# A change to a kernel

A Trainium2 kernel in raw Bass. Each change is traced through the code before it is run; then its result is given, and at the end why.

## The inputs

From the reference program:

~~~python
D_MODEL = 1024
BATCH = 1
SEQ = 2048
DEPTH = 1
DEC_BATCH = 8
DEC_SEQ = 1
PAST_LEN = 4096
PAGE_SIZE = 128
HEAD_DIM = 64
Q_BLOCK = 128
EPS = 1e-6
NEG_INF = -1e30
SCALE = HEAD_DIM ** -0.5
F32 = jnp.float32
A_WINDOWS = (128, 512, 2048)
A_DILATIONS = (1, 4, 16)
A_HPG = 2
A_HEADS = A_HPG * len(A_WINDOWS)
A_WIDTH = A_HEADS * HEAD_DIM
B_HEADS = 4
B_WIDTH = B_HEADS * HEAD_DIM
FGATE_BIAS0 = 8.0
C_HEADS = 6
C_INNER = C_HEADS * HEAD_DIM
C_GROUPS = 2
C_STATE = 128
C_CONV = 4
C_CONV_DIM = C_INNER + 2 * C_GROUPS * C_STATE
C_CHUNK = 128
MIX_WIDTH = A_WIDTH + B_WIDTH + C_INNER
D_FF = 2816
FFN_CONV = 3
REL_BUCKETS = 32
REL_MAX_DIST = 2048
IN_SIZES = (A_WIDTH, A_WIDTH, A_WIDTH, B_WIDTH, B_WIDTH, B_WIDTH, B_HEADS, C_INNER, C_CONV_DIM, C_HEADS)
IN_COLS = sum(IN_SIZES)
IN_SPLITS = tuple(int(s) for s in np.cumsum(IN_SIZES)[:-1])
kernel_name = "hybrid_dilated_fox_ssd_decoder_step"
~~~

The reference program's inputs, by name, type and shape:

~~~text
x_prompt: float32 [1, 2048, 1024]
x_sample: float32 [8, 1, 1024]
cache_win0: float32 [1, 8, 128, 2, 2, 64]
cache_win1: float32 [1, 8, 512, 2, 2, 64]
cache_win2: float32 [1, 8, 2048, 2, 2, 64]
cache_fox_kv: float32 [1, 320, 128, 2, 4, 64]
cache_fox_logf: float32 [1, 320, 128, 4]
state_ssm: float32 [1, 8, 6, 64, 128]
state_ssm_conv: float32 [1, 8, 3, 896]
state_ffn_conv: float32 [1, 8, 2, 2816]
page_table: int32 [8, 32]
rel_bias: float32 [32, 6]
ln_mix_w: float32 [1, 1024]
w_in: float32 [1, 1024, 3210]
fox_fgate_b: float32 [1, 4]
ssm_conv_w: float32 [1, 4, 896]
ssm_conv_b: float32 [1, 896]
ssm_dt_bias: float32 [1, 6]
ssm_A_log: float32 [1, 6]
ssm_D: float32 [1, 6]
ssm_norm_w: float32 [1, 384]
w_out: float32 [1, 1024, 1024]
ln_ffn_w: float32 [1, 1024]
w_up: float32 [1, 1024, 5632]
ffn_conv_w: float32 [1, 3, 2816]
ffn_conv_b: float32 [1, 2816]
w_down: float32 [1, 2816, 1024]
final_norm_w: float32 [1024]
~~~

## The kernel

This version passes the check below. Parts that the changes do not touch are left out, as marked.

~~~python
from contextlib import ExitStack, contextmanager
import numpy as np
import concourse.bass as bass
from concourse import mybir
F32 = mybir.dt.float32
F32R = mybir.dt.float32r
BF16 = mybir.dt.bfloat16
I32 = mybir.dt.int32
ALU = mybir.AluOpType
ACT = mybir.ActivationFunctionType
AX = mybir.AxisListType
P = 128
D_MODEL = 1024
KT = D_MODEL // P
SEQ = 2048
DEC = 8
TILES = SEQ // P
ALL_TILES = TILES + 1
# ... lines 19 to 27 left out
GROUPS = len(WINDOWS)
A_WIDTH = 384
B_HEADS = 4
B_WIDTH = B_HEADS * HD
C_HEADS = 6
C_INNER = C_HEADS * HD
C_GROUPS = 2
C_STATE = 128
C_CONV = 4
CONV_DIM = C_INNER + 2 * C_GROUPS * C_STATE
D_FF = 2816
FF_TILES = D_FF // P
# ... lines 40 to 42 left out
BQ = 3 * A_WIDTH
BK, BV, FL = BQ + B_WIDTH, BQ + 2 * B_WIDTH, BQ + 3 * B_WIDTH
COLS_A = FL + B_HEADS
CZ, CX, CDT = 0, C_INNER, C_INNER + CONV_DIM
COLS_B = CDT + C_HEADS
# ... lines 48 to 51 left out
        self.sem, self.base, self.n = sem, 0, 0
# ... lines 53 to 55 left out
    def link(self, eng, ins):
        self.mark(ins)
        eng.wait_ge(self.sem, self.base + self.n)
# ... lines 59 to 79 left out
def bcast(ap_tensor, offset, dims, parts=P):
    return bass.AP(tensor=ap_tensor, offset=offset, ap=[[0, parts]] + dims)
class Beside:
    def __init__(self, steps):
        self.steps = steps
        self.next_slot = next(steps, None)
    def until(self, slot):
# ... lines 87 to 93 stand in the diff
        def sem(name):
            return ctx.enter_context(nc.semaphore(f"fp_{name}"))
        H, AUG = self.H, self.AUG
# ... lines 97 to 100 left out
        self.k_aug = sb("k_aug", [P, TILES, H, AUG], F32R)
        self.pattern = sb("pattern", [H * AUG, H])
        self.fold = sb("fold", [P, HD])
# ... lines 104 to 110 stand in the diff
        self.rest = sb("rest", [P, DEC, H, PAGES])
        self.page_sum = sb("page_sum", [P, 2, H])
        (self.consts_landed, self.q_landed, self.k_landed, self.v_landed, self.table_landed, self.lf_ready, self.cum_mm,
         self.aug_ready, self.fixed, self.patterned, self.zeroed, self.lf_turned, self.lfT_ready, self.page_sums_ready,
# ... lines 115 to 118 left out
    def load(self, sp, pa, consts_d, table_d):
        def head(col):
            return pa[P:, col:col + HD].rearrange("(t p) e -> p t e", p=P)
        sp.dma_start(self.consts[:], consts_d).then_inc(self.consts_landed, 16)
        sp.dma_start(self.q_tok[:], head(BQ)).then_inc(self.q_landed, 16)
        sp.dma_start(self.k_tok[:], head(BK)).then_inc(self.k_landed, 16)
# ... lines 125 to 131 stand in the diff
        self.lf_row = lf_row.rearrange("p (k c) -> p k c", k=2)
        self.lfT = lfT.rearrange("p (k c) -> p k c", k=2)
# ... lines 134 to 140 left out
        H, consts = self.H, self.consts
# ... lines 142 to 164 left out
        H = self.H
# ... lines 166 to 180 left out
    def rates(self, v, gates):
        H, AUG, consts = self.H, self.AUG, self.consts
# ... lines 183 to 185 left out
        v.tensor_tensor(self.fold[:], consts[:, IDENT, 0:HD], consts[:, IDENT, HD:P], ALU.add)
        steps = consts[0:H * AUG, IDENT, 0:H * AUG].rearrange("p (h a) -> p h a", a=AUG)
# ... lines 188 to 195 stand in the diff
        n = TILES * self.H
        pe.wait_ge(self.lf_ready, 1)
# ... lines 198 to 200 left out
    def augment(self, v, dve, sums):
        n, H = TILES * self.H, self.H
# ... lines 203 to 208 left out
        dve.link(v, v.scalar_tensor_tensor(out=total[:], in0=inside, scalar=-1.0, in1=total[:],
                                           op0=ALU.mult, op1=ALU.subtract))
        dve.link(v, v.tensor_copy(k_aug[:, :, :, 0], total[:]))
        v.tensor_tensor(k_aug[:, :, :, 1], total[:], k_aug[:, :, :, 0].bitcast(F32), ALU.subtract)
        v.memset(k_aug[:, :, :, 2:4].bitcast(F32), 1.0).then_inc(self.aug_ready, 1)
# ... lines 214 to 219 stand in the diff
    NBLK = len(blocks)
    size = [4 * (q + 1) for _, q in blocks]
    first = [sum(size[:b]) for b in range(NBLK + 1)]
    SLOTS = first[NBLK]
    GROUP, PROBS = 4, 6
# ... lines 225 to 242 stand in the diff
    for b in range(NBLK):
        for i in range(size[b]):
            z_uses += parts_at.get((b, i), [])
# ... lines 246 to 252 left out
    part_no = {z: n + 1 for n, z in enumerate(parts)}
    low_no = {z: n + 1 for n, z in enumerate(lows)}
    F = B_WIDTH
    QUART = 4
    HALF = PAGES // 2
    QUARTS = HALF // QUART
# ... lines 259 to 263 left out
    def part_slot(a, step):
        return 5 + 9 * a + step
    with ExitStack() as ctx:
        def sb(name, shape, dt=F32):
            return ctx.enter_context(nc.sbuf_tensor(f"fp_{name}", shape, dt))
        def ps(name, shape):
            return ctx.enter_context(nc.psum_tensor(f"fp_{name}", shape, F32))
        def sem(name):
            return ctx.enter_context(nc.semaphore(f"fp_{name}"))
        consts, ident_b, mask_b, k_aug, pattern = (inputs.consts, inputs.ident_b, inputs.mask_b, inputs.k_aug,
                                                   inputs.pattern)
        q_tok, k_tok, v_tok, q_more, m_tok, table = (inputs.q_tok, inputs.k_tok, inputs.v_tok, inputs.q_more,
# ... lines 276 to 288 stand in the diff
        o_tok = sb("o_tok", [P, 4, HD])
        rest, rest_read = inputs.rest, inputs.rest_read
# ... lines 291 to 297 stand in the diff
        s_dec = sb("s_dec", [P, 2, H, HALF])
        p_dec = sb("p_dec", [P, 2, H, HALF])
# ... lines 300 to 308 left out
        den_dec = sb("den_dec", [P, DEC, H])
        o_heads = sb("o_heads", [P, DEC, F])
# ... lines 311 to 317 stand in the diff
        z_ps = ps("z", [P, QB])
        e_ps = ps("e", [P, QB])
        e_o, e_top, e_m = e_ps[:, 0:F], e_ps[:, F:F + P], e_ps[:, F + P:F + P + H]
        consts_landed, q_landed, k_landed, v_landed = (inputs.consts_landed, inputs.q_landed, inputs.k_landed,
                                                       inputs.v_landed)
        aug_ready, fixed = inputs.aug_ready, inputs.fixed
        k_zeroed, aug_spread, m_set = sem("k_zeroed"), sem("aug_spread"), sem("m_set")
        part_turned = sem("part_turned")
        part_hi = sem("part_hi")
        part_lo = sem("part_lo")
        scored = sem("scored")
        maxed = sem("maxed")
        m_ready = sem("m_ready")
        m_turned = sem("m_turned")
        m_rows = sem("m_rows")
# ... lines 333 to 335 left out
        summed = sem("summed")
        scale_in = sem("scale_in")
# ... lines 338 to 342 left out
        table_landed, own_landed, mask_set = inputs.table_landed, sem("own_landed"), sem("mask_set")
# ... lines 344 to 349 stand in the diff
            "top_ready", "md_ready", "p_in", "p_ready", "own_ready", "o_done", "o_read"))
# ... lines 351 to 362 left out
        @block.sync
# ... lines 364 to 370 stand in the diff
            for c in range(COLS):
                sp.dma_start(mask4[32 * c:32 * c + H], consts_d[0:H, IDENT, 0:H]).then_inc(own_landed, 16)
            sp.wait_ge(logf_stored, 32)
            sp.dma_start(logf[:].rearrange("p b h -> p (b h)"), bcast(logf_s_d.tensor, 0, [[1, DEC * H]])
                         ).then_inc(own_landed, 16)
# ... lines 376 to 385 left out
            def store(b):
                h, q = blocks[b]
# ... lines 388 to 393 stand in the diff
            for b, (h, q) in enumerate(blocks):
                for i in range(size[b]):
                    slot = first[b] + i
                    if i == min(5, size[b] - 1) and b > 0:
                        store(b - 1)
                    for g in range(H - 1):
# ... lines 400 to 414 stand in the diff
                        fetched += 1
            assert fetched == NQ
            store(NBLK - 1)
# ... lines 418 to 421 left out
            for k in range(2):
                sp.wait_ge(stored[k], 16 * (NBLK // 2))
            sp.wait_ge(out_stored, 16 * COLS)
# ... lines 425 to 439 stand in the diff
                for a in range(PARTS):
                    at = slot - part_slot(a, 0)
                    if at in range(0, 2 * QUARTS, 2):
                        product(a, at // 2)
        def decode_vector(v):
# ... lines 445 to 449 left out
            v.wait_ge(own_landed, 16 * (4 + COLS))
# ... lines 451 to 455 left out
            v.wait_ge(own_mult, 1)
# ... lines 457 to 459 left out
            def gather(a, k):
                n = a * QUARTS + k
                v.wait_ge(multiplied, n + 1)
                v.reduce_sum(s_dec[:, a % 2, :, QUART * k:QUART * k + QUART].rearrange("p h g -> p g h"),
                             prod[:, n % 2].rearrange("p g (h e) -> p g h e", e=HD), AX.X).then_inc(reduced, 1)
            def maximum(a):
                b, x = divmod(a, 2)
                v.wait_ge(reduced, (a + 1) * QUARTS)
                dve.link(v, v.scalar_tensor_tensor(out=s_dec[:, x], in0=s_dec[:, x], scalar=SCALE,
                                                   in1=rest[:, b, :, x * HALF:(x + 1) * HALF],
                                                   op0=ALU.mult, op1=ALU.add))
                v.reduce_max(top_dec[:, x], s_dec[:, x], AX.X).then_inc(top_ready, 1)
# ... lines 472 to 475 left out
            def shifted(a):
# ... lines 477 to 480 left out
                if a >= 2:
                    v.wait_ge(freed, (a - 1) * QUARTS)
                v.tensor_tensor(extra[:, x], before, m_dec[:, x], ALU.subtract)
                v.tensor_tensor(p_dec[:, x], s_dec[:, x], m_dec[:, x].unsqueeze(2).to_broadcast([P, H, HALF]),
                                ALU.subtract).then_inc(p_in, 1)
# ... lines 486 to 533 left out
        def decode_scalar(act):
            for a in range(PARTS):
# ... lines 536 to 538 left out
                act.activation(extra[:, a % 2], extra[:, a % 2], ACT.Exp).then_inc(p_ready, 1)
# ... lines 540 to 574 left out
        def _(pool):
            for k in range(2):
                pool.memset(k_more[0:HD, k].bitcast(F32), 0.0).then_inc(k_zeroed, 1)
            pool.memset(nothing[:], 0.0).then_inc(k_zeroed, 1)
            beside = Beside(decode_pool(pool))
# ... lines 580 to 589 stand in the diff
                        pool.tensor_copy(k_more[0:AUGS, 1], k_more[0:AUGS, 0].bitcast(F32)).then_inc(aug_spread, 1)
            beside.until(SLOTS + 100)
        @block.vector
        def _(v):
            beside = Beside(decode_vector(v))
            def low(kind, *at):
                if kind == "a":
                    return
# ... lines 598 to 604 stand in the diff
                    x, cs = at[0] % 2, slice(at[1] * QB, (at[1] + 1) * QB)
                    last = v.tensor_tensor(k_more[HD:P, x, cs], z[0:HD], k_both[0:HD, x, cs].bitcast(F32),
                                           ALU.subtract)
                last.then_inc(part_lo, 1)
# ... lines 609 to 639 stand in the diff
                if b >= 1:
                    v.wait_ge(stored[(b - 1) % 2], 16 * ((b - 1) // 2 + 1))
                v.tensor_tensor(o_tok[:], z_ps[:, 0:4 * HD].rearrange("p (j e) -> p j e", e=HD),
                                rden[:, b % 2].unsqueeze(2).to_broadcast([P, 4, HD]), ALU.mult).then_inc(o_ready, 1)
# ... lines 644 to 648 left out
            maximum(0, 2), maximum(0, 3)
            for b in range(NBLK):
                for i in range(size[b]):
# ... lines 652 to 658 stand in the diff
                        low(*part)
                    if i == 3 and b > 0:
# ... lines 661 to 667 left out
            v.tensor_tensor(out_dec.rearrange("p b (h e) -> p (b h) e", e=HD),
                            s_ps[:, 0].rearrange("p (h e) -> p h e", e=HD),
                            rden_dec[:].unsqueeze(2).to_broadcast([P, 2 * H, HD]), ALU.mult).then_inc(out_ready, 1)
        @block.scalar
        def _(act):
            beside = Beside(decode_scalar(act))
            def high(kind, *at):
# ... lines 675 to 681 stand in the diff
                    x, cs = (at[0] % 2, slice(at[1] * QB, (at[1] + 1) * QB)) if kind == "k" else (
                        0, slice(at[0] * QB, (at[0] + 1) * QB))
                    if kind == "k":
                        act.activation(k_both[0:HD, x, cs], z[0:HD], ACT.Copy)
                        last = act.activation(k_both[HD:P, x, cs], z[0:HD], ACT.Copy)
                    else:
                        last = act.activation(k_more[0:AUGS, x, cs], z[0:AUGS], ACT.Copy)
# ... lines 689 to 695 stand in the diff
                act.wait_ge(turned, u + 1)
                if u >= PROBS:
                    act.wait_ge(valued, (u - PROBS) // GROUP + 1)
                act.activation(probs[:, u % PROBS, 0:w], t_ps[:, u % 2, 0:w], ACT.Exp).then_inc(exped, 1)
            def exp_sum(b, n):
# ... lines 701 to 710 stand in the diff
                act.wait_ge(valued, first_group[b + 1])
                if b:
                    act.wait_ge(o_turned, b)
                act.activation(oT[:], o_ps[:], ACT.Copy).then_inc(o_copied, 1)
# ... lines 715 to 726 left out
            for b, (h, q) in enumerate(blocks):
                for i in range(size[b]):
                    beside.until(first[b] + i)
                    if i == 0 and b > 0:
                        copy_o(b - 1)
                    exp(b, i)
# ... lines 733 to 739 stand in the diff
            copy_o(NBLK - 1)
            beside.until(SLOTS + 100)
        @block.tensor
        def _(pe):
            beside = Beside(decode_tensor(pe))
            def z_wait(z):
# ... lines 746 to 749 left out
                if before[0] == "m":
                    pe.wait_ge(m_rows, before[1] + 1)
                elif before[0] == "o":
                    pe.wait_ge(o_ready, before[1] + 1)
                elif before[0] == "a":
                    pe.wait_ge(part_hi, part_no[before])
# ... lines 756 to 758 left out
            def part(kind, *at):
# ... lines 760 to 762 left out
                if kind == "q":
                    pe.wait_ge(q_landed, 16 * (h + 1))
# ... lines 765 to 774 left out
                last.then_inc(part_turned, 1)
            def score(b, n):
                (h, q), (j, k), u = blocks[b], tiles_in[b][n], first[b] + n
                w = QB if k < q else (j + 1) * P
# ... lines 779 to 785 stand in the diff
                        pe.wait_ge(aug_spread, 1)
                if j == 0:
                    pe.wait_ge(part_hi, max(part_no["k", h, k], part_no["a", k]))
# ... lines 789 to 796 stand in the diff
            def score_turned(b, i):
                (h, q), u = blocks[b], first[b] + i
                diag = max(-1, i - 4 * q)
                lo = max(0, diag) * P
                if u >= 2:
                    pe.wait_ge(exped, u - 1)
                if i == 0:
                    pe.wait_ge(m_rows, b + 1)
                if u == 1:
                    pe.wait_ge(part_lo, low_no["q", 1])
# ... lines 807 to 814 stand in the diff
            def value(b, g):
                (h, q), u = blocks[b], first[b] + GROUP * g
                pe.wait_ge(exped, u + GROUP)
                if g == 0:
                    pe.wait_ge(v_landed, 16 * (h + 1))
                    pe.wait_ge(part_hi, part_no["a", 1])
                    if b:
                        pe.wait_ge(o_copied, b)
                for k in range(GROUP):
                    i, at = GROUP * g + k, (k % 2) * HD
                    lo = max(0, i - 4 * q) * P
# ... lines 826 to 849 left out
            score(0, 2), score(0, 3)
            turn_max(0)
            for b in range(NBLK):
# ... lines 853 to 859 stand in the diff
                    for p in parts_at.get((b, i), []):
# ... lines 861 to 870 left out
            pe.wait_ge(summed, SLOTS)
            pe.wait_ge(o_read, PARTS)
            pe.wait_ge(o_ready, NBLK)
# ... lines 874 to 882 left out
MIX_C = C_INNER + 1
class LocalInputs:
    LANDED = 16 * 4
    def __init__(self, ctx, nc, landed):
        def sb(name, shape):
            return ctx.enter_context(nc.sbuf_tensor(name, shape, F32))
# ... lines 889 to 900 left out
def local_stage(nc, inputs, pa, pb, toep_d, gates, ma, mc, p_ssm_d, p_conv_d, ahead_of_projection):
# ... lines 902 to 904 left out
    RAWS, OUTS, BANKS = 8, 6, 3
    CT = CONV_DIM // P
    XT = C_INNER // P
    H = C_HEADS
    HG = H // C_GROUPS
    with ExitStack() as ctx:
        def sb(name, shape, dt=F32):
            return ctx.enter_context(nc.sbuf_tensor(name, shape, dt))
        def sem(name):
            return ctx.enter_context(nc.semaphore(name))
# ... lines 915 to 917 left out
        bias = sb("dp_bias", [P, 2 * GROUPS, 2 * P])
        blk = sb("dp_raw", [P, RAWS, 3, P])
        q_own = sb("dp_q_own", [P, 2, 2, P])
# ... lines 921 to 925 left out
        top = sb("dp_top", [P, 2, 2])
        neg = sb("dp_neg", [P, 2, 2])
# ... lines 928 to 935 left out
        diag = sb("sp_diag", [P, CT, C_CONV + 1, P])
# ... lines 937 to 969 left out
        turned, qk_ready, q_cleared, scored, max_ready, top_ready, exped, p_turned, pT_ready, pv, o_ready = (
# ... lines 971 to 991 left out
        def place(u):
# ... lines 993 to 1113 left out
        def _(act):
# ... lines 1115 to 1130 left out
            def exps(u):
# ... lines 1132 to 1134 left out
                lo = 0 if before(u) else P
                for h in range(2):
                    last = act.activation(probs[:, u % 2, h, lo:], s_sb[:, u % 2, h, lo:], ACT.Exp, scale=SCALE,
                                          bias=neg[:, u % 2, h:h + 1], accum_out=out[:, u % OUTS, P + 2 + h:P + 3 + h])
# ... lines 1139 to 1149 left out
            def square(c):
# ... lines 1151 to 1153 left out
                act.activation(sq_junk[:], y_out[:, c % 2, 0:C_INNER], ACT.Square,
                               accum_out=y_out[:, c % 2, C_INNER:MIX_C]).then_inc(squared, 1)
            for s in range(SLOTS):
# ... lines 1157 to 1166 left out
                if phase == 0 and now < TILES:
# ... lines 1168 to 1173 left out
                    for b in range(2):
                        lo, hi = 4 * b, min(4 * b + 4, CT)
# ... lines 1176 to 1215 left out
        def _(v):
# ... lines 1217 to 1251 left out
            def copy_p(u):
# ... lines 1253 to 1255 left out
                lo = 0 if before(u) else 1
                v.tensor_copy(pT[:, u % 2, :, lo:], w_ps[:, u % BANKS].rearrange("p (h k n) -> p h k n", h=2, k=2)
                              [:, :, lo:]).then_inc(pT_ready, 1)
            def maxima(u):
# ... lines 1260 to 1267 left out
                g, lo = u // TILES, 0 if before(u) else P
                for h in range(2):
                    last = v.tensor_tensor_reduce(
                        out=s_sb[:, u % 2, h, lo:], in0=w_ps[:, u % BANKS, 2 * P * h + lo:2 * P * (h + 1)],
                        in1=bias[:, 2 * g + h, lo:], scale=1.0, scalar=NEG, op0=ALU.add, op1=ALU.max,
                        accum_out=top[:, u % 2, h:h + 1])
# ... lines 1274 to 1294 left out
            def activate(c, half):
                lo, hi = (XT, CT) if half else (0, XT)
# ... lines 1297 to 1390 left out
            def score(u):
                pe.wait_ge(qk_ready, u + 1)
                for h in range(2):
                    at = w_ps[:, u % BANKS, 2 * P * h:2 * P * (h + 1)]
                    if before(u):
                        pe.matmul(at[:, 0:P], q_own[:, u % 2, h], kT[:, (u - 1) % 4], start=True, stop=True)
                    last = pe.matmul(at[:, P:2 * P], q_own[:, u % 2, h], kT[:, u % 4], start=True, stop=True)
                last.then_inc(scored, 1)
# ... lines 1399 to 1553 left out
    H = C_HEADS
# ... lines 1555 to 1570 left out
        def sb(name, shape, dt=F32):
            return ctx.enter_context(nc.sbuf_tensor(name, shape, dt))
        def ps(name, shape):
            return ctx.enter_context(nc.psum_tensor(f"{name}_ps", shape, F32))
        def sem(name):
            return ctx.enter_context(nc.semaphore(name))
# ... lines 1577 to 1584 left out
        top = sb("op_top", [P, ALL_TILES, 2])
# ... lines 1586 to 1633 left out
        s_ps = ps("sd_t", [P, 512])
# ... lines 1635 to 2259 left out
        self.at = [sum(self.widths[:b]) for b in range(self.nb + 1)]
# ... lines 2261 to 2263 left out
        blocks = prior.nb * FF_TILES if prior else 0
        ahead = prior.nb - self.nb if prior else 0
# ... lines 2266 to 2271 left out
def channel_mixer(nc, carried, h2_d, x2_d, w_up_d, w_down_d, small_d, final_w_d, edge, y_p_d, y_s_d, s_gate_d, p_edge_d, copied, copied_count, new_rows,
# ... lines 2273 to 2276 left out
    first = Half(True, 1, None)
# ... lines 2278 to 2281 left out
    with ExitStack() as ctx:
        def sb(name, shape, dt=F32):
            return ctx.enter_context(nc.sbuf_tensor(f"cm_{name}", shape, dt))
        def ps(name, shape):
            return ctx.enter_context(nc.psum_tensor(f"cm_{name}_ps", shape, F32))
        def sem(name):
            return ctx.enter_context(nc.semaphore(f"cm_{name}"))
# ... lines 2289 to 2333 left out
        squared, mean_ready, rooted, y_done = (sem(n) for n in ("squared", "mean_ready", "rooted", "y_done"))
# ... lines 2335 to 2471 left out
        def _(act):
# ... lines 2473 to 2505 left out
            def squares(H):
                for a, b in norms[halves.index(H)]:
                    for n in range(a, b):
# ... lines 2509 to 2514 left out
                        act.activation(gate[:, 1 if H is first else 0, HALO:HALO + D_MODEL], y[:, n], ACT.Square,
                                       accum_out=sq[:, halves.index(H), n:n + 1]).then_inc(squared, 1)
# ... lines 2517 to 2703 left out
        def _(pe):
            pe.sem_inc(upped, 2 * NB)
            pe.sem_inc(downed, 1)
            def project_up(H, i, s, part, ps_t, done):
                nb, at = H.nb, H.at
                n0 = (i * 2 + s) * nb
                for b in range(nb):
# ... lines 2711 to 2720 left out
                    for k in range(KT):
                        hi, lo = (w[:, s, k, part * P:(part + 1) * P] for w in (up_hi, up_lo))
# ... lines 2723 to 2734 left out
            def trip(H, i, final=False):
# ... lines 2736 to 2744 left out
                for n in range(H.yt):
# ... lines 2746 to 2753 left out
                    for b in range(2):
                        cs = slice(b * 512, (b + 1) * 512)
                        ts = slice(n * P, (n + 1) * P)
# ... lines 2757 to 2768 left out
def project(nc, area, fox, consts_d, table_d, w_a, w_b, xT_d, lnw_d, pa, pb, gate_bias_d, gates, logf_p_d, logf_s_d, logf_stored, mixes,
# ... lines 2770 to 2772 left out
    WIDE = max(n for _, n in A_BLOCKS + B_BLOCKS)
    HALF = TILES // 2
    HT = HALF * P
    BANKS, ROWS = 6, 4
    G = B_HEADS + C_HEADS
# ... lines 2778 to 2796 left out
    def place(t):
        return slice((t - 1) % HALF * P, ((t - 1) % HALF + 1) * P)
    with ExitStack() as ctx:
        def sb(name, shape, dt=F32):
            return ctx.enter_context(nc.sbuf_tensor(f"pj_{name}", shape, dt))
        def sem(name):
            return ctx.enter_context(nc.semaphore(f"pj_{name}"))
# ... lines 2804 to 2808 left out
        at_xT = at_row + ROWS * WIDE
# ... lines 2810 to 2817 left out
        row = area[:, at_row:at_xT].rearrange("p (r n) -> p r n", n=WIDE)
        ones = sb("ones", [P, MIX_A])
# ... lines 2820 to 2829 stand in the diff
        sum_ps = ctx.enter_context(nc.psum_tensor("pj_sum", [P, 512], F32))
# ... lines 2831 to 2837 left out
        squared, added, summed, mean_ready, rooted, rstd_ready = (sem(n) for n in (
# ... lines 2839 to 2854 left out
        def _(sp):
            def load_x(t):
                if t >= 2:
                    sp.wait_ge(hs_ready, t - 1)
                    sp.wait_ge(squared, t - 1)
# ... lines 2860 to 2884 left out
            sp.dma_start(bias[:], gate_bias_d.rearrange("(a g) -> a g", a=1).broadcast_to([P, G])).then_inc(z_landed, 16)
# ... lines 2886 to 2952 left out
        def _(act):
            def drain(n):
# ... lines 2955 to 2961 left out
                act.activation(row[0:m, n % ROWS, 0:wide], acc[0:m, n % BANKS, 0:wide], ACT.Copy,
                               scale=rstd[0:m, t:t + 1]).then_inc(evac, 1)
            def prepare(t):
# ... lines 2965 to 2973 left out
                act.activation(h_hi[:, :, place(t)], hs[:], ACT.Copy).then_inc(h_hi_ready, 1)
            def split(j, k):
# ... lines 2976 to 2982 left out
                act.activation(w_hi[:, j % 2, k, 0:n], w_raw[:, k, 0:n], ACT.Copy).then_inc(w_hi_ready, 1)
# ... lines 2984 to 2986 left out
            for n in range(N + 2):
# ... lines 2988 to 3002 left out
                if n == gate_step + 1:
                    act.wait_ge(mag_ready, 1)
                    act.activation(u[:], mag[:], ACT.Exp, scale=-1.0).then_inc(exp_done, 1)
        @block.vector
        def _(v):
# ... lines 3008 to 3024 left out
            def average(t):
                v.wait_ge(summed, max(t + 1, 2))
# ... lines 3027 to 3032 left out
            def join(n):
# ... lines 3034 to 3039 left out
                        dve.link(v, last)
# ... lines 3041 to 3046 stand in the diff
                dve.link(v, v.tensor_scalar(z[:, :, 0:B_HEADS], z[:, :, 0:B_HEADS], -1.0, None, ALU.mult))
                dve.link(v, v.tensor_scalar(mag[:], z[:], -1.0, None, ALU.mult))
                v.tensor_tensor(mag[:], mag[:], z[:], ALU.max).then_inc(mag_ready, 1)
# ... lines 3050 to 3080 left out
            for n in range(N + 2):
# ... lines 3082 to 3104 left out
                if n == page_step + 2:
                    v.wait_ge(squared, ALL_TILES)
                    v.wait_ge(summed, ALL_TILES)
# ... lines 3108 to 3163 left out
def program(nc, i, o):
    def scratch(name, shape):
        return nc.dram_tensor(name, shape, F32, kind="Internal").ap()
    T = ALL_TILES * P
    pa, pb = scratch("proj_a", [T, COLS_A]), scratch("proj_b", [T, COLS_B])
# ... lines 3169 to 3173 left out
    with ExitStack() as ctx:
# ... lines 3175 to 3184 left out
        area = ctx.enter_context(nc.sbuf_tensor("area", [P, 8 * D_MODEL], F32))
# ... lines 3186 to 3189 left out
        with ExitStack() as fox_ctx:
            fox = FoxInputs(fox_ctx, nc, local.consts)
# ... lines 3192 to 3299 left out
~~~

## The check

Each version is built for the chip and then run in the instruction-level simulator with its race detector on. The run must end, and the outputs must be finite and agree with the reference within bounds. A version can fail by a data race, a semaphore race, a deadlock, NaN or inf, wrong values, a read of memory that it has not written, or a refusal by the build. The simulator fills memory that was never written with NaN and refuses most reads of bytes that still belong to an earlier tile.

## Change 1, to the kernel above

~~~diff
--- before.py
+++ after.py
@@ -87,7 +87,7 @@
         while self.next_slot is not None and self.next_slot <= slot:
             self.next_slot = next(self.steps, None)
 class FoxInputs:
-    AUG, QB, H = 4, 512, B_HEADS
+    AUG, QB, H, QS = 4, 512, B_HEADS, 4
     def __init__(self, ctx, nc, consts):
         def sb(name, shape, dt=F32):
             return ctx.enter_context(nc.sbuf_tensor(f"fp_{name}", shape, dt))
@@ -104,7 +104,7 @@
         self.q_tok = sb("q_tok", [P, TILES, HD])
         self.k_tok = sb("k_tok", [P, TILES, HD])
         self.v_tok = sb("v_tok", [P, 2, TILES, HD])
-        self.q_more = sb("q_more", [P, 3, self.QB], F32R)
+        self.q_more = sb("q_more", [P, self.QS, self.QB], F32R)
         self.m_tok = sb("m_tok", [P, 2, 4, H, AUG], F32R)
         self.table = sb("table", [1, DEC * PAGES], I32)
         self.index = sb("index", [P, 2], I32)
@@ -125,7 +125,7 @@
         sp.dma_start(self.table[:], table_d).then_inc(self.table_landed, 16)
         sp.dma_start(self.v_tok[:, 0], head(BV)).then_inc(self.v_landed, 16)
     def fill(self, pool):
-        for r in range(3):
+        for r in range(self.QS):
             pool.memset(self.q_more[0:HD, r].bitcast(F32), 0.0).then_inc(self.zeroed, 1)
     def page_buffers(self, lf_row, lfT, page_sum_b, bank):
         H = self.H
@@ -188,8 +188,8 @@
         v.tensor_tensor(self.pattern[:], steps[:, :, 0], steps[:, :, 1], ALU.add).then_inc(self.patterned, 1)
         v.tensor_copy(self.lf[:], gates[:, 1:ALL_TILES, 0:self.H]).then_inc(self.lf_ready, 1)
         v.wait_ge(self.patterned, 1)
-        v.wait_ge(self.zeroed, 3)
-        for r in range(3):
+        v.wait_ge(self.zeroed, self.QS)
+        for r in range(self.QS):
             v.tensor_copy(self.q_more[0:H * AUG, r], self.pattern[:, 0:1].to_broadcast([H * AUG, self.QB])
                           ).then_inc(self.fixed, 1)
     def cumulate(self, pe, sums):
@@ -214,6 +214,7 @@
 def fox_stage(nc, area, load_next, inputs, pa, consts_d, gates, mb, kv_d, logf_s_d, logf_stored):
     H = B_HEADS
     QB = 512
+    QS = inputs.QS
     AUG = 4
     AUGS = H * AUG
     blocks = [(h, q if h % 2 == 0 else 3 - q) for h in range(H) for q in range(4)]
@@ -225,18 +226,32 @@
     first_group = [f // GROUP for f in first]
     tiles_in = [[(j, k) for k in range(q + 1) for j in range(4)] for _, q in blocks]
     scores_at = {}
-    for b in range(NBLK - 1):
-        within = {4: 4 if size[b + 1] == 8 else 3, 8: 7, 12: 10, 16: 14}[size[b]]
-        for n in range(size[b + 1]):
-            scores_at.setdefault((b, n * within // size[b + 1]), []).append(n)
+    ahead = [(b, n) for b in range(1, NBLK) for n in range(size[b])]
+    place = [(b, i) for b in range(NBLK) for i in range(size[b])]
+    wanted = {}
+    for b in range(1, NBLK):
+        within = {4: 4 if size[b] == 8 else 3, 8: 7, 12: 10, 16: 14}[size[b - 1]]
+        for n in range(size[b]):
+            wanted[b, n] = first[b - 1] + n * within // size[b]
+    at = first[12] - 2
+    for b in range(11, 4, -1):
+        earliest = first[b - 3] + 6 if size[b - 3] > 6 else first[b - 2]
+        for n in range(size[b] - 1, -1, -1):
+            limit = first[b] - 2 if n == size[b] - 1 else at
+            at = min(at - (0.75 if b >= 8 else 1), limit)
+            wanted[b, n] = max(min(int(at), wanted[b, n]), earliest)
+    for b, n in ahead:
+        scores_at.setdefault(place[wanted[b, n]], []).append((b, n))
+    assert sorted(wanted.values()) == [wanted[k] for k in ahead]
     keys_at = {(0, 3): (0, 2), (1, 5): (0, 3),
                (2, 5): (1, 0), (2, 7): (1, 1), (2, 9): (1, 2), (3, 5): (1, 3),
                (5, 5): (2, 0), (5, 7): (2, 1), (5, 9): (2, 2), (6, 5): (2, 3),
                (9, 5): (3, 0), (10, 5): (3, 1), (10, 7): (3, 2), (10, 9): (3, 3)}
     parts_at = {at: [("k", *part)] for at, part in keys_at.items()}
     parts_at[0, 0], parts_at[1, 6] = [("a", 2)], [("a", 3)]
-    for b in range(NBLK - 2):
-        parts_at[b, 1] = [("q", b + 2)]
+    parts_at[0, 1], parts_at[0, 2] = [("q", 2)], [("q", 3)]
+    for b in range(1, NBLK - QS + 1):
+        parts_at[b, 1] = [("q", b + QS - 1)]
     parts_first = [("q", 0), ("k", 0, 0), ("a", 0), ("q", 1), ("k", 0, 1), ("a", 1)]
     keys_done = {h: next(at for at, part in keys_at.items() if part == (h, 3)) for h in range(H)}
     z_uses = parts_first + [("m", 0)]
@@ -276,13 +291,13 @@
                                                      inputs.m_tok, inputs.table)
         fold = inputs.fold
         nothing = sb("nothing", [P, HD])
-        q_both = sb("q_both", [P, 3, QB], F32R)
+        q_both = sb("q_both", [P, QS, QB], F32R)
         k_both = sb("k_both", [P, 2, SEQ], F32R)
         k_more = sb("k_more", [P, 2, SEQ], F32R)
         probs = sb("probs", [P, PROBS, QB])
-        neg = sb("neg", [P, 2, 4, 4])
-        den = sb("den", [P, 2, 4, 4])
-        scale = sb("scale", [P, 2, 4, 4])
+        neg = sb("neg", [P, QS, 4, 4])
+        den = sb("den", [P, QS, 4, 4])
+        scale = sb("scale", [P, QS, 4, 4])
         top = sb("top", [P, 2, 4])
         rden = sb("rden", [P, 2, 4])
         oT = sb("oT", [P, QB])
@@ -291,7 +306,7 @@
         kv_low = sb("kv_low", [P, (RING - 4) * QUART, 2, F])
         kv_high = area[:].rearrange("p (g k f) -> p g k f", k=2, f=F)
         prod = sb("prod", [P, 2, QUART, F])
-        q_own = sb("q_own", [P, DEC, F])
+        q_own = sb("q_own", [P, 2, F])
         v_own = sb("v_own", [DEC, F])
         logf = sb("logf", [P, DEC, H])
         mask4 = sb("mask4", [P, H])
@@ -311,7 +326,8 @@
         rden_dec = sb("rden_dec", [P, 2 * H])
         spare = area[:]
         k_own = spare[:, 4096:6144].rearrange("p (b f) -> p b f", b=DEC)
-        out_dec = q_own[:, 0:2]
+        q_all = spare[:, 6144:8192].rearrange("p (b f) -> p b f", b=DEC)
+        out_dec = q_own[:]
         s_ps = ps("s", [P, 3, QB])
         t_ps = ps("t", [P, 2, QB])
         o_ps = ps("o", [P, QB])
@@ -344,6 +360,7 @@
         top_turned, diag_ready, sums_ready, rest_ready = (sem(n) for n in (
             "top_turned", "diag_ready", "sums_ready", "rest_ready"))
         own_mult, setup_done = sem("own_mult"), sem("setup_done")
+        q_in = [sem("q_in0"), sem("q_in1")]
         page_landed = [sem(f"page_landed{n}") for n in range(RING)]
         freed, multiplied, reduced = sem("freed"), sem("multiplied"), sem("reduced")
         top_ready, md_ready, p_in, p_ready, own_ready, o_done, o_read = (sem(n) for n in (
@@ -364,7 +381,9 @@
         def _(sp):
             def head(col, h):
                 return pa[P:, col + h * HD:col + (h + 1) * HD].rearrange("(t p) e -> p t e", p=P)
-            sp.dma_start(q_own[:], bcast(pa.tensor, BQ, [[COLS_A, DEC], [1, F]])).then_inc(own_landed, 16)
+            def load_q(b):
+                sp.dma_start(q_own[:, b % 2], bcast(pa.tensor, b * COLS_A + BQ, [[1, F]])).then_inc(q_in[b % 2], 16)
+            sp.dma_start(q_all, bcast(pa.tensor, BQ, [[COLS_A, DEC], [1, F]])).then_inc(own_landed, 16)
             sp.dma_start(k_own, bcast(pa.tensor, BK, [[COLS_A, DEC], [1, F]])).then_inc(own_landed, 16)
             sp.dma_start(v_own[:], pa[0:DEC, BV:FL]).then_inc(own_landed, 16)
             sp.wait_ge(mask_set, 1)
@@ -388,6 +407,7 @@
                 sp.wait_ge(o_ready, b + 1)
                 rows_q = mb[P + q * QB:P + (q + 1) * QB, h * HD:(h + 1) * HD].rearrange("(j p) e -> p j e", p=P)
                 sp.dma_start(rows_q, o_tok[:]).then_inc(stored[b % 2], 16)
+            load_q(0), load_q(1)
             for n in range(7):
                 fetch(n)
             fetched = 7
@@ -400,15 +420,20 @@
                         if (b, i - 1) == keys_done[g]:
                             sp.wait_ge(part_turned, part_no["k", g, 3])
                             sp.dma_start(k_tok[:], head(BK, g + 1)).then_inc(k_landed, 16)
+                    if i == 3 and b % 4 == 0 and h + 1 < H:
+                        sp.wait_ge(part_turned, part_no["q", b + 3])
+                        sp.dma_start(q_tok[:], head(BQ, h + 1)).then_inc(q_landed, 16)
                     if i == 2 and b % 4 == 1 and h + 1 < H:
-                        sp.wait_ge(part_turned, part_no["q", b + 2])
-                        sp.dma_start(q_tok[:], head(BQ, h + 1)).then_inc(q_landed, 16)
                         sp.wait_ge(valued, first_group[4 * h])
                         sp.dma_start(v_tok[:, (h + 1) % 2], head(BV, h + 1)).then_inc(v_landed, 16)
                     if slot == SET_UP + 1:
                         sp.wait_ge(setup_done, 1)
                     if slot == SLOTS // 2:
                         load_next(sp)
+                    for s in range(2, DEC):
+                        if slot == part_slot(2 * s - 3, 9):
+                            sp.wait_ge(multiplied, (2 * s - 2) * QUARTS)
+                            load_q(s)
                     while slot > SET_UP and fetched < NQ and (
                             fetched < RING or part_slot((fetched - RING) // QUARTS, 18) <= slot):
                         fetch(fetched)
@@ -425,15 +450,17 @@
         def decode_pool(pool):
             yield 2
             pool.wait_ge(own_landed, 16 * (4 + COLS))
-            pool.tensor_tensor(k_own, q_own[:], k_own, ALU.mult).then_inc(own_mult, 1)
+            pool.tensor_tensor(k_own, q_all, k_own, ALU.mult).then_inc(own_mult, 1)
             def product(a, k):
                 n = a * QUARTS + k
                 pool.wait_ge(page_landed[n % RING], 16 * QUART * (n // RING + 1))
+                if a % 2 == 0 and k == 0:
+                    pool.wait_ge(q_in[a // 2 % 2], 16 * (a // 4 + 1))
                 if n >= 2:
                     pool.wait_ge(reduced, n - 1)
                 for pair in (slice(0, 2), slice(2, 4)):
                     last = pool.tensor_tensor(prod[:, n % 2, pair], quarter(n)[:, pair, 0],
-                                              q_own[:, a // 2:a // 2 + 1].to_broadcast([P, 2, F]), ALU.mult)
+                                              q_own[:, a // 2 % 2:a // 2 % 2 + 1].to_broadcast([P, 2, F]), ALU.mult)
                 last.then_inc(multiplied, 1)
             for slot in range(part_slot(0, 0), part_slot(PARTS, 0)):
                 yield slot
@@ -580,10 +607,10 @@
             for b in range(NBLK):
                 for i in range(size[b]):
                     beside.until(first[b] + i)
-                    if i == 2 and 3 <= b + 2 < NBLK:
+                    if i == 2 and QS <= b + QS - 1 < NBLK:
                         pool.wait_ge(turned, first[b])
-                        to = blocks[b + 2][0]
-                        pool.tensor_copy(q_more[0:AUGS, (b + 2) % 3], pattern[:, to:to + 1].to_broadcast([AUGS, QB])
+                        to = blocks[b + QS - 1][0]
+                        pool.tensor_copy(q_more[0:AUGS, (b + QS - 1) % QS], pattern[:, to:to + 1].to_broadcast([AUGS, QB])
                                          ).then_inc(fixed, 1)
                     if b == 2 and i == 0:
                         pool.wait_ge(part_hi, part_no["a", 3])
@@ -598,7 +625,7 @@
                 v.wait_ge(part_hi, part_no[kind, *at])
                 z = bank_of((kind, *at))
                 if kind == "q":
-                    r = at[0] % 3
+                    r = at[0] % QS
                     last = v.scalar_tensor_tensor(out=q_both[HD:P, r], in0=z[0:HD], scalar=SCALE,
                                                   in1=q_both[0:HD, r].bitcast(F32), op0=ALU.mult, op1=ALU.subtract)
                 else:
@@ -609,31 +636,30 @@
             def maximum(b, n):
                 q, (j, k) = blocks[b][1], tiles_in[b][n]
                 w = QB if k < q else (j + 1) * P
-                if n == 0:
+                v.wait_ge(scored, first[b] + n + 1)
+                last = v.reduce_max(neg[:, b % QS, j, k:k + 1], s_ps[:, (first[b] + n) % 3, 0:w], AX.X, negate=True)
+                last.then_inc(maxed, 1)
+                if n == size[b] - 1:
+                    v.wait_ge(maxed, first[b + 1])
+                    dve.link(v, v.tensor_reduce(top[:, b % 2], neg[:, b % QS, :, 0:q + 1], AX.X, ALU.min))
+                    h = blocks[b][0]
                     if b >= 2:
                         v.wait_ge(m_turned, b - 1)
                     if b < 2 or blocks[b - 2][0] != blocks[b][0]:
                         dve.link(v, v.memset(m_tok[:, b % 2].bitcast(F32), 0.0))
                         dve.link(v, v.memset(m_tok[:, b % 2, :, blocks[b][0], 0:2].bitcast(F32), 1.0))
-                v.wait_ge(scored, first[b] + n + 1)
-                last = v.reduce_max(neg[:, b % 2, j, k:k + 1], s_ps[:, (first[b] + n) % 3, 0:w], AX.X, negate=True)
-                last.then_inc(maxed, 1)
-                if n == size[b] - 1:
-                    v.wait_ge(maxed, first[b + 1])
-                    dve.link(v, v.tensor_reduce(top[:, b % 2], neg[:, b % 2, :, 0:q + 1], AX.X, ALU.min))
-                    h = blocks[b][0]
                     dve.link(v, v.tensor_copy(m_tok[:, b % 2, :, h, 2], top[:, b % 2]))
                     v.tensor_tensor(m_tok[:, b % 2, :, h, 3], top[:, b % 2], m_tok[:, b % 2, :, h, 2].bitcast(F32),
                                     ALU.subtract).then_inc(m_ready, 1)
-                    v.tensor_tensor(scale[:, b % 2, :, 0:q + 1], top[:, b % 2].unsqueeze(2).to_broadcast([P, 4, q + 1]),
-                                    neg[:, b % 2, :, 0:q + 1], ALU.subtract).then_inc(scale_in, 1)
+                    v.tensor_tensor(scale[:, b % QS, :, 0:q + 1], top[:, b % 2].unsqueeze(2).to_broadcast([P, 4, q + 1]),
+                                    neg[:, b % QS, :, 0:q + 1], ALU.subtract).then_inc(scale_in, 1)
             def denominators(b):
                 q = blocks[b][1]
                 v.wait_ge(summed, first[b + 1])
                 v.wait_ge(scale_ready, b + 1)
-                dve.link(v, v.tensor_tensor(scale[:, b % 2, :, 0:q + 1], scale[:, b % 2, :, 0:q + 1],
-                                            den[:, b % 2, :, 0:q + 1], ALU.mult))
-                dve.link(v, v.reduce_sum(rden[:, b % 2], scale[:, b % 2, :, 0:q + 1], AX.X))
+                dve.link(v, v.tensor_tensor(scale[:, b % QS, :, 0:q + 1], scale[:, b % QS, :, 0:q + 1],
+                                            den[:, b % QS, :, 0:q + 1], ALU.mult))
+                dve.link(v, v.reduce_sum(rden[:, b % 2], scale[:, b % QS, :, 0:q + 1], AX.X))
                 dve.link(v, v.reciprocal(rden[:, b % 2], rden[:, b % 2]))
             def normalise(b):
                 v.wait_ge(o_turned, b + 1)
@@ -652,7 +678,7 @@
                     if first[b] + i > SET_UP:
                         beside.until(first[b] + i)
                     for n in scores_at.get((b, i), []):
-                        maximum(b + 1, n)
+                        maximum(*n)
                     if i == 1:
                         denominators(b)
                     for part in parts_at.get((b, i), []):
@@ -675,7 +701,7 @@
                 act.wait_ge(part_turned, part_no[kind, *at])
                 z = bank_of((kind, *at))
                 if kind == "q":
-                    r = at[0] % 3
+                    r = at[0] % QS
                     act.activation(q_both[0:HD, r], z[0:HD], ACT.Copy, scale=SCALE)
                     last = act.activation(q_more[HD:P, r], z[0:HD], ACT.Copy, scale=SCALE)
                 else:
@@ -689,7 +715,7 @@
                 last.then_inc(part_hi, 1)
             def shift(b):
                 act.wait_ge(m_turned, b + 1)
-                act.activation(q_more[0:AUGS, b % 3], z_ps[0:AUGS], ACT.Copy).then_inc(m_rows, 1)
+                act.activation(q_more[0:AUGS, b % QS], z_ps[0:AUGS], ACT.Copy).then_inc(m_rows, 1)
             def exp(b, i):
                 u, q = first[b] + i, blocks[b][1]
                 w = QB - max(0, i - 4 * q) * P
@@ -701,10 +727,10 @@
                 q, (j, k), u = blocks[b][1], tiles_in[b][n], first[b] + n
                 s = s_ps[:, u % 3, 0:QB if k < q else (j + 1) * P]
                 act.wait_ge(maxed, u + 1)
-                act.activation(s, s, ACT.Exp, bias=neg[:, b % 2, j, k:k + 1],
-                               accum_out=den[:, b % 2, j, k:k + 1]).then_inc(summed, 1)
+                act.activation(s, s, ACT.Exp, bias=neg[:, b % QS, j, k:k + 1],
+                               accum_out=den[:, b % QS, j, k:k + 1]).then_inc(summed, 1)
             def exp_scale(b):
-                at = scale[:, b % 2, :, 0:blocks[b][1] + 1]
+                at = scale[:, b % QS, :, 0:blocks[b][1] + 1]
                 act.wait_ge(scale_in, b + 1)
                 act.activation(at, at, ACT.Exp).then_inc(scale_ready, 1)
             def copy_o(b):
@@ -733,7 +759,7 @@
                     for part in parts_at.get((b, i), []):
                         high(*part)
                     for n in scores_at.get((b, i), []):
-                        exp_sum(b + 1, n)
+                        exp_sum(*n)
                 if b + 1 < NBLK:
                     shift(b + 1)
                     exp_scale(b + 1)
@@ -779,7 +805,7 @@
                 if u >= 3:
                     pe.wait_ge(summed, u - 2)
                 if n == 0:
-                    pe.wait_ge(fixed, max(b + 1, 3))
+                    pe.wait_ge(fixed, max(b + 1, QS))
                     pe.wait_ge(part_hi, part_no["q", b])
                     pe.wait_ge(part_lo, low_no["q", b])
                     if h == 1:
@@ -789,8 +815,8 @@
                     pe.wait_ge(part_lo, low_no["k", h, k])
                 out, x = s_ps[:, u % 3, 0:w], h % 2
                 ts, ks = slice(j * P, (j + 1) * P), slice(k * QB, k * QB + w)
-                pe.matmul(out, q_both[:, b % 3, ts], k_both[:, x, ks], start=True, stop=False)
-                last = pe.matmul(out, q_more[:, b % 3, ts], k_more[:, x, ks], start=False, stop=(k < q))
+                pe.matmul(out, q_both[:, b % QS, ts], k_both[:, x, ks], start=True, stop=False)
+                last = pe.matmul(out, q_more[:, b % QS, ts], k_more[:, x, ks], start=False, stop=(k < q))
                 if k == q:
                     last = pe.matmul(s_ps[:, u % 3, w - P:w], ident_b[:], mask_b[:], start=False, stop=True)
                 last.then_inc(scored, 1)
@@ -807,8 +833,8 @@
                 x = h % 2
                 out = t_ps[:, u % 2, 0:QB - lo]
                 ks = slice(i * P, (i + 1) * P)
-                pe.matmul(out, k_both[:, x, ks], q_both[:, b % 3, lo:QB], start=True, stop=False)
-                last = pe.matmul(out, k_more[:, x, ks], q_more[:, b % 3, lo:QB], start=False, stop=(diag < 0))
+                pe.matmul(out, k_both[:, x, ks], q_both[:, b % QS, lo:QB], start=True, stop=False)
+                last = pe.matmul(out, k_more[:, x, ks], q_more[:, b % QS, lo:QB], start=False, stop=(diag < 0))
                 if diag >= 0:
                     last = pe.matmul(t_ps[:, u % 2, 0:P], mask_b[:], ident_b[:], start=False, stop=True)
                 last.then_inc(turned, 1)
@@ -853,7 +879,7 @@
                 for i in range(size[b]):
                     beside.until(first[b] + i)
                     for n in scores_at.get((b, i), []):
-                        score(b + 1, n)
+                        score(*n)
                     score_turned(b, i)
                     if i % GROUP == 1 and i > 1:
                         value(b, i // GROUP - 1)
@@ -2820,10 +2846,9 @@
         mean, root, rstd = (area[:, at_mean + k * ALL_TILES:at_mean + (k + 1) * ALL_TILES] for k in range(3))
         tmp = sb("tmp", [P, 1])
         z = area[:, at_z:at_mean].rearrange("p (t h) -> p t h", h=G)
-        mag = sb("mag", [P, ALL_TILES, G])
-        u = sb("u", [P, ALL_TILES, G])
-        ratio = sb("ratio", [P, ALL_TILES, G])
-        z_sq = sb("z_sq", [P, ALL_TILES, G])
+        at_mag = at_xT + 2 * fox.H * P
+        mag, u, ratio, z_sq = (area[:, at_mag + k * ALL_TILES * G:at_mag + (k + 1) * ALL_TILES * G].rearrange(
+            "p (t h) -> p t h", h=G) for k in range(4))
         ser = mag
         bias = sb("bias", [P, G])
         acc = ctx.enter_context(nc.psum_tensor("pj_acc", [P, BANKS, 512], F32))
@@ -3041,6 +3066,7 @@
                 last.then_inc(joined, 1)
             def gate_values():
                 full = [P, ALL_TILES, G]
+                v.wait_ge(squared, ALL_TILES)
                 v.wait_ge(z_landed, 16 * 5)
                 v.wait_ge(z_cleared, 1)
                 dve.link(v, v.tensor_tensor(z[:], z[:], bias[:].unsqueeze(1).to_broadcast(full), ALU.add))
~~~

### Trace

1. Hunks in order.
 - `QS = 4`: `q_more` goes from 3 to 4 slots, with `fill`, `zeroed` and `fixed` counts to match.
 - `wanted` gives scores their own slots, up to three blocks ahead. `parts_at` moves the q parts.
 - `q_both` gets 4 slots; `neg`, `den`, `scale` go from 2 to 4.
 - `q_own` shrinks to 2 rows. `q_all` is area columns 6144:8192. `out_dec` becomes `q_own[:]`. New semaphores `q_in`.
 - Sync: `load_q`, and the `q_tok` reload moved to i == 3 of blocks 0, 4, 8.
 - Pool: `product` waits on `q_in`; the pattern copy uses QS.
 - Vector: `m_tok` clearing moves to the last `maximum`. Modulo changes on ACT and PE.
 - Projection: `mag, u, ratio, z_sq` move into area at `at_mag`, with a new wait on `squared`.

2. Block table. Sizes are 4,8,12,16,16,12,8,4,4,8,12,16,16,12,8,4. `first` is 0,4,12,24,40,56,68,76,80,84,92,104,120,136,148,156,160.

3. `wanted` by hand, starting at 118.
 - b=11: n=15 has limit 102 and old place 101, so 101; the run falls by 0.75 to n=0: 90.75, place 90.
 - b=10: n=11 at 90, n=4 and n=3 at 84, n=0 at 81 (81.75).
 - b=9: n=7 at 81, then 80, 79, 78, 78, 77, 76, n=0 at 75; earliest is 68+6=74.
 - b=8: 72, 73, 74, 75. b=7: 68, 69, 70, 71.
 - b=6 and b=5 keep their old places (b=6 ends at 64, b=5 at 52).
 - b=12 begins at 104, after 101. The sequence is sorted, so the assert holds and `u` stays in issue order.

4. Could more scores share a slot than the three S banks allow? PE's `score` waits `summed >= u-2`, while ACT runs `exp` of the slot before its `exp_sum`. Up to three scores in a slot need only earlier slots' sums. The changed slots hold at most two: for example, 75 has (8,3),(9,0); 81 has (9,7),(10,0); 84 has (10,3),(10,4); 90 has (10,11),(11,0). No cycle arises.

5. Are Q parts present before each score? Initial q0, q1; q2 at slot 1, q3 at slot 2; afterwards q(b+3) at (b,1). Block 8: part at slot 57, score at 72. Block 9: 69 against 75. Block 10: 77 against 81. Block 11: 81 against 90. Block 15: part at (12,1), the last of `range(1, 13)`. Block 2 scores from 4, block 3 from 12. All precede.

6. `fixed`: four at start, then one for blocks 4..15 at (b,2), b=1..12. Score b waits `max(b+1, 4)`; block 4 needs 5, supplied at slot 6. Block 11 needs 12, supplied at slot 82, before 90. The copied slot (b+3)%4 = (b-1)%4 was last read by block b-1's turned scores, covered by `turned >= first[b]`. For ACT and DVE writes to `q_both`, the part at (b,1) follows block b-1's matmuls on PE; the TensorE page states matmuls complete in program order, so `part_turned` covers them.

7. Keys under early scores: head 2 key tiles are placed at 61, 63, 65 and 73. Score (8,0) at 72 needs tile 0, (9,4) at 78 tile 1, (11,12) at 99 tile 3. Head 3 keys at 89, 97, 99, 101 replace half 1, whose head 1 ended at slot 79; block 12 scores begin at 104. Good.

8. `q_tok`: q3 is turned at slot 2, and Sync at slot 3 waits `part_no["q", 3]`, then loads head 1; q4 at (1,1) needs `q_landed` 32. In block 4 it waits q7, placed at (4,1), and q8 is at (5,1). Block 8 waits q11 at (8,1). Closed.

9. Statistics. `maximum(9,7)` at slot 81 waits `m_turned >= 8`, which is `turn_max(7)`, run at the end of block 6. For b=8 at slot 75 the need is `turn_max(6)`, end of block 5. No circular wait, and `m_tok[b % 2]` is free after it. Clearing precedes the value writes through `dve.link`, so columns are written in order. `neg`, `den`, `scale` of b and b+4: scores reach at most three blocks ahead; `maximum(9,0)` at 75 comes after `denominators(5)` at 57, which ends in linked operations. `top` is read only by DVE between `maximum` calls, and `m_ready` keeps its place.

10. Shift: `shift(b+1)` replaces the pattern rows at the end of block b, after PE's `turn_max`; all scores of b+1 end by `first[b+1]-2`. No early score loses its pattern.

11. Decode Q ring. Loads 0 and 1 raise separate semaphores. `load_q(2)` comes at slot 5+9+9=23 after `multiplied >= 8`, which is parts 0 and 1, exactly the readers of row 0. Part 4 starts at slot 41 and waits `q_in[0] >= 32`. `load_q(7)` is at slot 113 after 48 products (parts 0..11); part 14 starts at 131 and waits `q_in[1] >= 64`, the fourth load of row 1. One load is in flight per semaphore, as the Trainium skill's DMA page asks. The last products of part 1 come at slot 20, so Sync does not wait on pages it has yet to fetch, given ring fetches placed one part early.

12. `q_all` is 8*256=2048 columns, ending at 8192, beside `k_own`. `own_landed` still counts 4 + COLS. Pool reads it before `own_mult`; Sync waits `setup_done` before the later ring fetches, and DVE waited `own_mult` in setup. The line raising `setup_done` is left out. `out_dec` is written after every product was reduced, so its new home is free.

13. Gate buffers. Each is 17*10=170 columns, 680 in all, from `at_xT + 1024`. Could x tiles still be there? `z_landed` of 80 brings back every tile's projections, so the tiles were prepared, and `squared >= ALL_TILES` covers the other reader. Whether the page buffers also use this range depends on left-out lines; the offset 2*H*P equals one page row buffer. This stays undecided, and no printed line overlaps it.

14. Space: `q_both` and `q_more` add 2048 bytes each and the statistics 384; `q_own` drops 6144 and the four gate buffers leave 2720. Fox shrinks and the projection shrinks. New operands are SBUF access patterns, legal for Pool and DVE.

15. Nothing printed fails. The riskiest new access is the early Q overwrite in the two-row ring, closed by `sp.wait_ge(multiplied, (2 * s - 2) * QUARTS)` and by the `q_in` wait; next is the placement of the gate buffers in area, whose layout is partly unseen. The forecast is a pass.

Verdict before the run: it passes the check (chance of passing: 82 in 100).

### Result

The version passed the check. It also gave the right result on a Trainium2 chip.

## Why change 1 passed

A near version failed with a data race:

~~~text
RaceCondition: Single-core race (core 0)
WRITE(fp_q_tok) without proper synchronization with prior op READ(fp_q_tok) which is PE instruction #2853, but this WRITE is only synchronized with PE instructions through #2843. The current op is SDMA packets on HWDGE queue of SP (qSPDynamicHW) engines 0,1,2,3,4,5,6,7,8,9,10,11,12,13,14,15 (#238 on engine 0).
Prior Instruction I-11817 :  PE Matmult wait:S[fp_q_landed]>=16 out=[dt.float32@fp_z_set:[[512, 64], [1, 128]]] in=[dt.float32@sp_consts_set:[[768, 128], [1, 128]], dt.float32@fp_q_tok_set+512:[[1024, 128], [1, 64]]] start_tensor_calc=True stop_tensor_calc=True is_transpose=True tile_size=(128, 64) tile_position=(0, 0) 
[cut]
~~~

From that version to this one:

~~~diff
--- before.py
+++ after.py
@@ -249,6 +249,7 @@
                (9, 5): (3, 0), (10, 5): (3, 1), (10, 7): (3, 2), (10, 9): (3, 3)}
     parts_at = {at: [("k", *part)] for at, part in keys_at.items()}
-    parts_at[0, 0], parts_at[1, 6], parts_at[0, 2] = [("a", 2)], [("a", 3)], [("q", 2)]
-    for b in range(NBLK - QS + 1):
+    parts_at[0, 0], parts_at[1, 6] = [("a", 2)], [("a", 3)]
+    parts_at[0, 1], parts_at[0, 2] = [("q", 2)], [("q", 3)]
+    for b in range(1, NBLK - QS + 1):
         parts_at[b, 1] = [("q", b + QS - 1)]
     parts_first = [("q", 0), ("k", 0, 0), ("a", 0), ("q", 1), ("k", 0, 1), ("a", 1)]
~~~

The riskiest place is the single `q_tok` buffer. At `i == 3` of block 0, Sync waits `part_turned, part_no["q", b + 3]`, then overwrites `q_tok` with head 1. That one count covers q2's reads only if q2 is turned before q3. The line `parts_at[0, 1], parts_at[0, 2] = [("q", 2)], [("q", 3)]` keeps this order. PE's matmuls complete in program order (the Trainium skill, TensorE page), so q3's count includes q2. In heads 1 and 2 the order also ascends: q5, q6, q7 at (2,1), (3,1), (4,1), and q9, q10, q11 at (6,1), (7,1), (8,1).

The near version put q2 at (0,2), while its loop from b = 0 put q3 at (0,1). `part_no["q", 3]` was then the smaller count. The message names a transpose reading `fp_q_tok_set+512`. With 64 columns a tile that is tile 8, the first of q2. It is PE #2853, while the write was synchronized only through #2843, so the DMA write had no order after q2's reads.

The kernel before the change was protected too: q2 stood at (0,1), q3 at (1,1), and the load waited for q3 at (1,2). The rule comes from the code and the message: of PE's instructions, one counted wait covers only those up to the one that raises the count.

The trace in hindsight. Steps 5 and 8 decide it: q2 at slot 1, q3 at slot 2, and Sync's wait for q3 at slot 3. Step 8 never says that the wait must also cover q2, and step 15 ranks other accesses as riskiest, so the deciding order is recorded but not argued. Step 10 is false: "all scores of b+1 end by `first[b+1]-2`". Score (1,7) stands at 7*4//8 = 3, which is `first[1]-1`; it still precedes `shift(1)`. Steps 11, 12 and 13 rest partly on left-out lines: ring fetches "placed one part early", the raise of `setup_done`, and the area layout. The pass settles these for the simulator, and the separate chip run gave the right result.

To carry over. When transposes sharing one source buffer are rescheduled and its reload waits on one block's count, check that every other reader of the buffer comes earlier in that count.
